# A change to a kernel

A Trainium2 kernel in raw Bass. Each change is traced through the code before it is run; then its result is given, and at the end why.

## The inputs

From the reference program:

~~~python
D_MODEL = 1024
BATCH = 1
SEQ = 256
DEPTH = 2
DEC_BATCH = 8
DEC_SEQ = 4
PAST_LEN = 2048
PAGE_SIZE = 128
POOL_WINDOWS = (2, 4, 8, 16)
N_POOL_GROUPS = len(POOL_WINDOWS)
POOL_GROUP = D_MODEL // 8
POOL_W = N_POOL_GROUPS * POOL_GROUP
POOL_STATE = max(POOL_WINDOWS) - 1
ATT_GROUPS = ((128, 1), (512, 4), (2048, 16))
N_ATT_GROUPS = len(ATT_GROUPS)
HEAD_DIM = 64
HEADS_PER_GROUP = D_MODEL // 128
N_ATT_HEADS = N_ATT_GROUPS * HEADS_PER_GROUP
GROUP_W = HEADS_PER_GROUP * HEAD_DIM
QKV_W = N_ATT_GROUPS * GROUP_W
ATT_OUT_W = GROUP_W
N_BRANCH = 2
IN_COLS = POOL_W + 3 * QKV_W + N_BRANCH * D_MODEL
Q_BLOCK = 128
ALIBI_MAX = 8.0
D_FF = ((8 * D_MODEL // 3 + 255) // 256) * 256
N_EXPERTS = 8
TOP_K = 2
D_FF_EXPERT = 7 * D_MODEL // 2
MOE_BLOCK_ROWS = 512
N_DENSE = (DEPTH + 1) // 2
N_MOE = DEPTH // 2
RMS_EPS = 1e-6
NEG_INF = -1e30
kernel_name = 'hybrid_pool_dilated_attn_decoder_step'
~~~

The reference program's inputs, by name, type and shape:

~~~text
x_prompt: float32 [1, 256, 1024]
x_sample: float32 [8, 4, 1024]
state_pool: float32 [2, 8, 15, 512]
cache_kv_g0: float32 [2, 8, 128, 2, 8, 64]
cache_kv_g1: float32 [2, 8, 512, 2, 8, 64]
cache_kv_g2: float32 [2, 8, 2048, 2, 8, 64]
norm_attn: float32 [2, 1024]
w_in: float32 [2, 1024, 7168]
q_norm: float32 [2, 64]
k_norm: float32 [2, 64]
w_pool: float32 [2, 4, 128, 128]
pool_scale: float32 [2, 512]
w_branch_pool: float32 [2, 512, 1024]
w_branch_attn: float32 [2, 512, 1024]
w_out: float32 [2, 1024, 1024]
norm_ffn: float32 [2, 1024]
w1_dense: float32 [1, 1024, 2816]
w3_dense: float32 [1, 1024, 2816]
w2_dense: float32 [1, 2816, 1024]
router_w: float32 [1, 1024, 8]
router_b: float32 [1, 8]
we_gate: float32 [1, 8, 1024, 3584]
we_up: float32 [1, 8, 1024, 3584]
we_down: float32 [1, 8, 3584, 1024]
~~~

## The kernel

This version passes the check below. Parts that the changes do not touch are left out, as marked.

~~~python
import numpy as np
from contextlib import ExitStack
import concourse.bass as bass
from concourse import mybir
from concourse.alu_op_type import AluOpType as ALU
F32 = mybir.dt.float32
I32 = mybir.dt.int32
U32 = mybir.dt.uint32
F32R = mybir.dt.float32r
ACT = mybir.ActivationFunctionType
AX = mybir.AxisListType
PART = 128
D = 1024
KT = D // PART
SEQ, DB, DS = 256, 8, 4
NS = DB * DS
T = SEQ + NS
LAYERS = 2
H, HD, G = 8, 64, 3
GW = H * HD
J = GW // PART
QKV = G * GW
HEADS = G * H
# ... lines 24 to 26 left out
IN_COLS = POOL_W + 3 * QKV + 2 * D
# ... lines 28 to 43 left out
HB = 2
BH = DB // HB
ROWS = BH * DS * H
# ... lines 47 to 51 left out
EA = (0, EW[0])
# ... lines 53 to 55 left out
SLOPES = np.exp2(-8.0 * np.arange(1, G * H + 1) / (G * H)).astype(np.float32).reshape(G, H)
def shape_constants():
# ... lines 58 to 61 left out
    keys = np.arange(SEQ)[None, :]
    for at, g, d in ((0, 0, 2 * p - keys), (SEQ, 0, 2 * p + 1 - keys), (2 * SEQ, 1, 2 * (p - f)), (2 * SEQ + PART, 2, 2 * (p - f))):
# ... lines 64 to 69 left out
    b, t, h = row // (DS * H), row // H % DS, row % H
    old = np.full((ROWS, G, PART), NEG)
    new = np.full((ROWS, HB, G, NS), NEG)
    key = np.arange(PART)
    kb, kt = np.arange(NS) // DS, np.arange(NS) % DS
    for g in range(G):
# ... lines 76 to 78 left out
        for half in range(HB):
            dn = t[:, None] - kt[None, :]
            ok = (kb[None, :] == b[:, None] + half * BH) & ((dn >= 0) if g == 0 else (dn == 0))
            new[:, half, g] = np.where(ok, -SLOPES[g][h][:, None] * dn, NEG)
    own = (np.arange(GW)[None, :] // HD == h[:, None])
    pick = (row[:, None] // H == np.arange(BH * DS)[None, :])
# ... lines 85 to 91 left out
def value_steps():
    out, v = [], 0
    for gate, n in enumerate(V_BEHIND):
        out.append(("G", gate))
# ... lines 96 to 99 left out
def chunk_kinds():
    steps = ["W" if kind == "G" else "C" for kind, _ in V_STEPS]
    return ["W"] * N_IN + ["C"] * (N_CACHE // 2) + steps + ["W"] * (KT + N_DENSE)
class Tally:
    def __init__(self, sem, layer, before=0):
        self.sem, self.layer, self.before = sem, layer, before
    def at(self, L, n):
        return self.before + L * self.layer + n
class Banks:
    def __init__(self):
        self.where, self.uses, self.turn = {}, [0] * 8, {}
    def put(self, name, pool=tuple(range(8))):
        n = self.turn.get(pool, 0)
# ... lines 113 to 117 left out
def prompt_units():
    return [(j, qt) for j in range(J) for qt in range(2)]
# ... lines 120 to 123 left out
K_STORES = [(g, tt) for g in range(G) for tt in range(3) if (g, tt) != (0, 0)]
def cache_tiles():
    out = [(0, b, 0, b, None) for b in range(BH)]
    for g in (1, 2):
        for t in range(DS):
            out += [(1 + DS * (g - 1) + t, b, g, b, t) for b in range(BH)]
    return out
TILES = cache_tiles()
# ... lines 132 to 143 stand in the diff
for _i in range(3):
    AFTER[16 + 2 * _i] = [("bc", 4 * _i + _x) for _x in range(4)]
    AFTER.setdefault(28 + 2 * _i, []).extend([("bc", 12 + 4 * _i + _x) for _x in range(4)])
ROW_TILES = {31: [("kt", 0), ("vt", 0)], 32: [("vt", 1)], 34: [("kt", 1)], 35: [("kt", 2), ("vt", 2)]}
for _n, _kinds in ROW_TILES.items():
    for _kind, _g in _kinds:
        AFTER.setdefault(_n, []).extend((_kind, _g, tt) for tt in range(3) if (_kind, _g, tt) != ("kt", 0, 0))
# ... lines 151 to 156 left out
def section_attention():
    js = [(("ssq", 0), None)]
    js += [(("u", c), None) for c in range(PG)]
    for n in range(36):
# ... lines 161 to 163 left out
        js += [(job, SIX) for job in AFTER.get(n, [])]
        if n == SCORES_AT:
            js += [(("S", 0, he), SUMS) for he in range(2)]
    for v in range(NU + 1):
        if v + 1 < NU:
            js += [(("S", v + 1, he), UPOOL) for he in range(2)]
# ... lines 170 to 173 left out
        if v < NU:
            js += [(("T", v, he), UPOOL) for he in range(2)]
    for half in range(HB):
        js.append((("ss", half), ST_BANKS))
        for n in range(0 if half else REST, NT):
# ... lines 179 to 181 left out
    js += [(("OS", half), O_BANKS) for half in range(HB)]
# ... lines 183 to 226 left out
        for job, pool in section:
# ... lines 228 to 231 left out
N_IN = (IN_COLS - 2 * D) // 256
N_CACHE = 2 * HB * (1 + 2 * BH)
N_MERGE = 3 * KT // 2 + KT // 2
N_ATT = N_IN + N_CACHE + N_MERGE
# ... lines 236 to 241 left out
    at, out, held = 0, [], []
# ... lines 243 to 249 left out
        at = (at + n) % UNITS_HELD
# ... lines 251 to 254 left out
C_CACHE, C_MERGE, C_UP, C_DOWN = N_IN, N_IN + N_CACHE, N_ATT, N_ATT + N_UP
# ... lines 256 to 266 left out
W_MERGE, W_BRANCH, W_OUT, W_UP, W_DOWN = N_IN, N_IN + KT, N_IN + 3 * KT // 2, NW_ATT, NW_ATT + N_UP
# ... lines 268 to 271 left out
DMAS = [1] * (N_IN + N_CACHE + KT) + [2] * (KT // 2) + [1] * (KT // 2 + N_DENSE)
# ... lines 273 to 275 left out
def build(nc, io):
# ... lines 277 to 284 left out
    with ctx:
        sem = lambda name: ctx.enter_context(nc.semaphore(name))
        low_part = ctx.enter_context(nc.sbuf_tensor("low_part", [PART, LOW], F32))
        high_part = ctx.enter_context(nc.sbuf_tensor("high_part", [PART, HIGH], F32))
        psum = ctx.enter_context(nc.psum_tensor("psum", [PART, 8, 512], F32))
        place = {"at": 0}
        def take(n, at=None):
            if at is None:
                at = place["at"]
                place["at"] = at + -(-n // 8) * 8
            return at
        def view(at, *shape):
            n = int(np.prod(shape))
            assert at + n <= LOW or LOW <= at and at + n <= LOW + HIGH, (at, n)
            flat = low_part[:, at:at + n] if at < LOW else high_part[:, at - LOW:at - LOW + n]
            if len(shape) == 1:
                return flat
            names = "abcd"[:len(shape)]
            kw = {names[i]: shape[i] for i in range(1, len(shape))}
            return flat.rearrange(f"p ({' '.join(names)}) -> p {' '.join(names)}", **kw)
# ... lines 305 to 310 left out
        def strided(base, skip, *dims):
            return bass.AP(base.tensor, base.offset + skip, [list(base.ap[0])] + [list(d) for d in dims])
        ring_at = take(RING * CH)
        ws_at = take(SRING * 2 * CH)
        xs_at = take(2 * KT * T)
        q_at = take(12 * T)
        k_at = take(12 * T)
        v_at = take(9 * 512)
        att_at = take(J * T)
        pool_at = take(PG * T)
        p_at = take(5 * 768)
        w_pool_at = take(PG * 128)
# ... lines 323 to 325 left out
        ident = view(take(128), 128)
        band = view(take(2 * QUAD), 2 * QUAD)
        dist = view(take(6 * 128), 6 * 128)
        inv_count = view(take(PG * 16), PG, 16)
        bias_old = view(take(G * 128), G, 128)
        bias_new = view(take(HB * G * NS), HB, G, NS)
        own_head = view(take(GW), GW)
        pick = view(take(BH * DS), BH * DS)
        const_end = place["at"]
        ones = view(take(128), 128)
        eps = view(take(1), 1)
        gains = view(take(LAYERS * N_GAIN), LAYERS * N_GAIN)
        gain = view(take(N_GAIN), N_GAIN)
        q_gain = view(take(1), 1)
        router = view(take(KT * NE), KT, NE)
# ... lines 341 to 347 stand in the diff
        strips_at = take(PG * UW)
# ... lines 349 to 357 stand in the diff
        xn = work
        xn_split = split_view("xn_split", xs_at, 2, KT, T)
        qT, kT = view(q_at, 12, T), view(k_at, 12, T)
        v_tok = view(v_at, 3, G, 512)
        attT = view(att_at, J, T)
        poolT = view(pool_at, PG, T)
        probs = [view(p_at + 512 * i, 512) for i in range(4)]
        probsT = [view(p_at + 512 * (4 + i), 512) for i in range(2)]
        head_sq = view(work_at, KT, T)
        vT = [view(work_at + 4 * (g % 2) * T, 4, T) for g in range(G)]
        window = [view(p_at + 768 * i, UW) for i in range(2)]
        first_mean = view(p_at + 768 * 2, 16)
# ... lines 370 to 374 left out
        q_all = view(strips_at, 12, BH, DS, H)
        q_one_at = strips_at + 12 * ROWS
        q_one = view(q_one_at, 2 * J, BH * DS, 32)
        assert 12 * ROWS + 2 * J * BH * DS * 32 <= place["at"] - strips_at
        s_probs = [view(p_at + 480 * i, G, 160) for i in range(HB)]
        sp_at = [p_at + 960, v_at]
        sp_all = [view(a, BH, DS * H) for a in sp_at]
        sp_one = [view(a + ROWS, 2, BH * DS, 32) for a in sp_at]
        sp_new = [view(a + ROWS + 1024, G, ROWS) for a in sp_at]
        o_own = view(p_at + 2496, GW)
        free_half = [(L * NW_LAYER + W_MERGE + 1) % SRING for L in range(LAYERS)]
        cacheT = [[view(ws_at + 2 * CH * free_half[L] + GW * i, J, 128) for i in range(CACHE_SLOTS)] for L in range(LAYERS)]
        gate = [view(q_at + T * i, T) for i in range(2 * KT)]
        prod = [view(q_at + T * (2 * KT + i), T) for i in range(4)]
        merged_split = [split_view("merged_high", att_at, KT, T), split_view("merged_low", p_at, KT, T)]
        assert pool_at == att_at + J * T
# ... lines 391 to 475 left out
        zeroed = Tally(sem("sample_tiles_zeroed"), 4)
        filled = Tally(sem("queries_placed"), 16 * HB)
# ... lines 478 to 491 left out
        scored = Tally(sem("cache_chunk_scored"), (NQ - 1) * HB)
        s_max = Tally(sem("s_max_ready"), HB)
        s_exp = Tally(sem("s_exp_ready"), HB)
        s_rden = Tally(sem("s_rden_ready"), HB)
        s_p = Tally(sem("s_probs_ready"), HB)
# ... lines 497 to 503 stand in the diff
        gap_done = sem("gap_exp_ready")
        flags_ready = sem("flags_ready")
        m_hot = sem("onehot_ready")
        x_hot = sem("extra_onehot_ready")
# ... lines 508 to 514 left out
            def ps(self, job):
                return psum[:, self.bank(job), :]
# ... lines 517 to 519 left out
            def wait_full(self, e, job):
                b, u = self.where[job]
                e.wait_ge(full[b], self.base(b) + u + 1)
# ... lines 523 to 551 left out
        def wait_cache_slot(e, L, S, m):
            q = m // BH - CACHE_SLOTS // BH
            if q >= 0:
                half, n = q // NQ, q % NQ
                if n == NQ - 1:
                    S.wait_full(e, ("ss", half))
# ... lines 558 to 562 left out
        def through_extras(e, item):
            e.wait_ge(flags_ready, 1)
            items = e.value_load(flags_i[0:1, 2, EXTRA - 1:EXTRA], min_val=NE, max_val=ITEMS)
            with e.If(items > NE):
                with e.Fori(0, EXTRA) as x:
                    flag = e.value_load(flags_i[0:1, 0, bass.ds(x, 1)], min_val=0, max_val=1)
# ... lines 569 to 574 stand in the diff
            for tt, (a, n) in enumerate(TT):
                src = io["x_prompt"][0, a:a + n, :] if tt < 2 else io["x_sample"].rearrange("b t d -> (b t) d")
                e.dma_start(x_raw[0:n, tt, :], src).then_inc(small_loaded, 16)
            e.dma_start(view(const_at, const_end - const_at), io["const_a"]).then_inc(small_loaded, 16)
            def send(L, c, parts):
# ... lines 580 to 587 left out
                for dst, src in parts:
                    e.dma_start(dst, src).then_inc(loaded[c % RING], 16)
            def columns(w, a):
                return w.rearrange("(k p) n -> p k n", p=PART)[:, :, a:a + 256]
            def send_attention(L):
                for c in range(N_IN):
                    send(L, c, [(view(slot(c), KT, 256), columns(io["w_in"][L], 256 * c))])
                def send_cache(c):
                    kv, half, n = CACHE_ORDER[c] // (HB * NQ), CACHE_ORDER[c] // NQ % HB, CACHE_ORDER[c] % NQ
                    b0 = half * BH
                    if n == 0:
                        src = io["cache_kv_g0"][L, b0:b0 + BH, :, kv].rearrange("b m h d -> m b (h d)")
                    else:
                        g, t = 1 + (n - 1) // DS, (n - 1) % DS
                        src = io[f"cache_kv_g{g}"][L, b0:b0 + BH].rearrange(
                            "b (m r) v h d -> m r b v (h d)", r=DIL[g])[:, t, :, kv]
                    send(L, c, [(view(slot(c), BH, 512), src)])
# ... lines 605 to 630 left out
            send_attention(0)
            send_dense()
            send_attention(1)
            e.wait_ge(lo_ready, NW)
            e.wait_ge(split_used, NW)
# ... lines 636 to 643 stand in the diff
                for c in range(N_EXPERT):
                    _, n, last_held = E_CHUNKS[c]
                    e.wait_ge(expert_used, seq * N_EXPERT + N_EXPERT + last_held + 1)
                    if c < 4 * KT:
                        g, b, k = c // (2 * KT), c // KT % 2, c % KT
                        dst, src = expert_chunk(c), io[("we_gate", "we_up")[b]][0, ex, 128 * k:128 * (k + 1), 4 * EA[g]:4 * EA[g] + n]
                    else:
                        i = c - 4 * KT
                        dst, src = expert_chunk(c).rearrange("p (f n) -> p f n", f=2), down[:, 2 * i:2 * i + 2, :]
                    e.dma_start(dst, src).then_inc(expert_loaded[c % E_SEMS], 16)
# ... lines 654 to 662 left out
        def _(e):
# ... lines 664 to 704 left out
            turn(pre.ps(("gain", 0))[:, 0:LAYERS * N_GAIN], gain_raw[0:LAYERS * N_GAIN, :], full[pre.bank(("gain", 0))])
            e.wait_ge(ones_set, 3)
            xn_parts = [xn_split[:, 0], xn_split[:, 1]]
            def attention(L):
# ... lines 709 to 724 left out
                def head_factors(c):
# ... lines 726 to 731 left out
                    for i in range(4):
                        p = slice(QUAD * i, QUAD * (i + 1))
                        mm(S.ps(("bc", c + i))[:, 0:T], v_tok[p, 0, 2, 128 * row:128 * (row + 1)],
                           head_rms[p, c // 12, :], True, True, full[S.bank(("bc", c + i))])
                def turn_rows(job, tile, a, n, count=4, strided=False):
                    S.wait_free(e, job)
                    for i in range(count):
                        turn(S.ps(job)[0:n, 128 * i:128 * (i + 1)],
                             tile_tokens(tile(i)[:, 0:SEQ], a // 128) if strided else tile(i)[:, a:a + n],
                             full[S.bank(job)] if i == count - 1 else None)
                def scores(v):
                    j, qt = UNITS[v]
                    for he in range(2):
                        S.wait_free(e, ("S", v, he))
                    for g in range(G):
                        at, w = BLOCK_AT[g], BLOCK_W[g]
                        for he in range(2):
                            p = slice(64 * he, 64 * he + 64)
                            keys = kT[p, 4 * g + j, 0:SEQ]
                            mm(S.ps(("S", v, he))[:, at:at + w], tile_tokens(qT[p, 4 * g + j, 0:SEQ], qt),
                               tile_tokens(keys, qt) if g else keys, True, True,
                               full[S.bank(("S", v, he))] if g == G - 1 else None)
                for c in range(PG):
                    column_tile(("u", c), c, xl_ready.at(L, 0) if c == 0 else None)
                for n in range(36):
# ... lines 757 to 759 left out
                    for job in AFTER.get(n, []):
# ... lines 761 to 764 left out
                        elif job == ("ut", 0):
                            S.wait_read(e, ("u", PG - 1))
                            turn_rows(job, lambda k: uflat[:, k, 16:16 + SEQ], SEQ - STATE, STATE)
# ... lines 768 to 775 left out
                        elif kind == "yp":
# ... lines 777 to 783 left out
                        else:
                            S.wait_read(e, ("zv", 4 * i + 3))
                            turn_rows(job, lambda k: vT[i][:, k, :], *TT[job[2]], strided=i > 0 and job[2] < 2)
# ... lines 787 to 789 left out
                def turn_probs(v):
                    for he in range(2):
                        job, u = ("T", v, he), 2 * v + he
# ... lines 793 to 800 left out
                def values(v):
# ... lines 802 to 804 left out
                    for he in range(2):
                        S.wait_read(e, ("T", v, he))
                    for i, (g, kt) in enumerate(((0, 0), (0, 1), (1, qt), (2, qt))):
                        for he in range(2):
                            h = 2 * j + he
                            mm(S.ps(job)[64 * he:64 * he + 64, 0:128], v_tok[:, kt, g, 64 * h:64 * h + 64],
                               probsT[he][:, 128 * i:128 * (i + 1)], i == 0, i == 3,
                               full[S.bank(job)] if (he, i) == (1, 3) else None)
                def cache_tile(kv, half, n):
                    where, i, g, b, t = TILES[n]
                    c = CACHE_CHUNK[(HB * kv + half) * NQ + where]
# ... lines 816 to 818 left out
                def release(n):
                    if n == NT - 1 or TILES[n + 1][0] != TILES[n][0]:
                        done.append(raw_used)
                def turn_cache(half, n):
# ... lines 823 to 825 left out
                    for j in range(J):
                        turn(S.ps(job)[:, 128 * j:128 * (j + 1)], tile[:, 128 * j:128 * (j + 1)],
                             full[S.bank(job)] if j == J - 1 else None)
                    release(n)
                def score_new(half):
                    job = ("ss", half)
                    S.wait_free(e, job)
                    e.wait_ge(filled.sem, filled.at(L, 16 * (half + 1)))
                    for g in range(G):
                        for j in range(J):
                            mm(S.ps(job)[:, 160 * g + 128:160 * (g + 1)],
                               q_all[:, 4 * g + j].rearrange("p b t h -> p (b t h)"), kT[:, 4 * g + j, SEQ:T],
                               g == 0 and j == 0, False, mixed=True)
                def score_chunk(q):
                    half, n0 = q // NQ, q % NQ * BH
                    job = ("ss", half)
                    for n in range(n0, n0 + BH):
                        S.wait_read(e, ("kT", half, n))
                    for j in range(J):
                        for n in range(n0, n0 + BH):
                            _, _, g, b, t = TILES[n]
                            inc = None
                            if (j, b) == (J - 1, BH - 1):
                                inc = full[S.bank(job)] if n == NT - 1 else scored.sem
                            qs = (q_all[:, j, b].rearrange("p t h -> p (t h)") if g == 0
                                  else q_one[:, 4 * (g - 1) + j, DS * b + t, :])
                            mm(S.ps(job)[32 * b:32 * b + 32, 160 * g:160 * g + 128], qs,
                               cacheT[L][(BH * q + b) % CACHE_SLOTS][:, j, :], False, (n0 + BH, j) == (NT, J - 1), inc, mixed=True)
                def turn_s_probs(half):
                    e.wait_ge(s_p.sem, s_p.at(L, half + 1))
                    for name, lo, n in (("pt", 0, 128), ("pn", 128, NS)):
                        job = (name, half)
                        S.wait_free(e, job)
                        for g in range(G):
                            turn(S.ps(job)[0:n, 128 * g:128 * (g + 1)], s_probs[half][:, g, lo:lo + n],
                                 full[S.bank(job)] if g == G - 1 else None)
                LAG = 2
# ... lines 863 to 869 stand in the diff
                    if m == NT + PT_AT:
                        turn_s_probs(0)
                for v in range(NU + 1):
                    if v + 1 < NU:
# ... lines 874 to 884 left out
                for m in range(REST, HB * NT + LAG):
                    cache_step(m)
                def gather_heads(half):
# ... lines 888 to 890 left out
                    for j in range(J):
                        mm(S.ps(job)[:, 16 * j:16 * (j + 1)], o_own[:, 128 * j:128 * (j + 1)], pick, True, True,
                           full[S.bank(job)] if j == J - 1 else None)
                def cache_values(v):
                    half = v // NQ
                    job = ("OS", half)
                    if v % NQ == 0:
# ... lines 898 to 900 left out
                        for g in range(G):
                            mm(S.ps(job), sp_new[half][0:NS, g, :], v_tok[0:NS, 2, g, :], g == 0, False, mixed=True)
                    for n in range(v % NQ * BH, (v % NQ + 1) * BH):
                        _, _, g, b, t = TILES[n]
                        tile = cache_tile(1, half, n)
                        p = sp_all[half][:, b, :] if g == 0 else sp_one[half][:, g - 1, DS * b + t, :]
                        last = n == NT - 1
# ... lines 908 to 968 left out
            def turn_tokens(name, src):
                for tt, (a, n) in enumerate(TT):
                    for hf in range(2):
                        job = (name, tt, hf)
                        P.wait_free(e, job)
                        for i in range(4):
                            turn(P.ps(job)[0:n, 128 * i:128 * (i + 1)], src[:, 4 * hf + i, a:a + n],
# ... lines 976 to 1020 left out
            def item(i, seq, kind):
                I = item_sec(seq, kind)
                ahead = kind in ("first", "steady")
                rows = xe_all[:, 0 if kind == "extra" else i]
# ... lines 1025 to 1035 left out
                def combine(name, tt):
                    for x in range(4):
                        I.wait_free(e, (name, tt, x))
                    for a in range(2):
                        for r in range(SB):
                            for x in range(4):
                                p, job, last = slice(QUAD * x, QUAD * (x + 1)), (name, tt, x), (a, r) == (1, SB - 1)
# ... lines 1043 to 1051 left out
                def four_columns(g, b, k):
# ... lines 1053 to 1055 left out
                    for r in range(SB):
# ... lines 1057 to 1059 left out
                        for x in range(4):
                            mm(I.ps(job)[QUAD * x:QUAD * (x + 1), 0:EW[g]], rows[:, k, QUAD * r:QUAD * (r + 1)], w[:, x, :],
# ... lines 1062 to 1122 left out
        def _(e):
            def copy(S, job, out, in_):
                S.wait_full(e, job)
                S.freed(e.activation(out, in_, ACT.Copy), job)
            def norm(L, S, i, w=None, after=None):
                for k in range(KT):
                    if after is not None:
                        after[0].wait_read(e, (after[1], k))
# ... lines 1131 to 1136 stand in the diff
                c, gw = C_OF[w], L * NW_LAYER + w
                wait_chunk(e, L, c)
                if gw >= SRING:
                    e.wait_ge(split_used, gw - SRING + 1)
                e.activation(w_split[gw % SRING][:, 0, :], view(slot(c), CH), ACT.Copy).then_inc(hi_ready, 1)
# ... lines 1142 to 1146 left out
            for name in ("norm_attn", "norm_ffn", "pool_scale"):
                src = io[name].rearrange("l (k p) -> (l k) p", p=PART)
                e.dma_start(gain_raw[at:at + src.shape[0], :], src).then_inc(gains_loaded, 16)
                at += src.shape[0]
            for name in ("q_norm", "k_norm"):
                for he in range(2):
                    e.dma_start(gain_raw[at:at + LAYERS, 64 * he:64 * he + 64], io[name]).then_inc(gains_loaded, 16)
                at += LAYERS
# ... lines 1155 to 1158 left out
            def attention(L):
# ... lines 1160 to 1172 left out
                for n in range(37):
                    if n % 2 == 0 and n // 2 + 3 < N_IN:
                        split_high(L, n // 2 + 3)
                    c = n - 1
                    if 0 <= c < 24:
# ... lines 1178 to 1181 left out
                        S.freed(e.activation(qT[:, c, :] if c < 12 else kT[:, c - 12, :], S.ps(("z", c))[:, 0:T], ACT.Copy),
                                ("z", c))
                    elif c >= 24:
                        v = c - 24
                        copy(S, ("zv", v), vT[v // 4][:, v % 4, :], S.ps(("zv", v))[:, 0:T])
# ... lines 1187 to 1189 left out
                    if c in (13, 25):
                        job = ("hs", (c - 13) // 12)
                        S.wait_full(e, job)
                        S.freed(e.activation(head_rms[:, job[1], :], S.ps(job)[:, 0:T], ACT.Sqrt,
                                             bias=eps[:, 0:1], scale=1.0 / HD), job)
                    for job in AFTER.get(c, []):
                        if job[0] == "vt":
                            _, g, tt = job
# ... lines 1198 to 1204 stand in the diff
                scale(0)
                scale(1)
                for v in range(NU + 1):
                    for he in range(2):
                        for m in step_tiles(v, he):
                            cache_copy(m)
                        if v + 1 < NU:
                            soften(2 * (v + 1) + he)
                    if v < NU:
                        for he in range(2):
                            copy(S, ("T", v, he), probsT[he], S.ps(("T", v, he)))
                    if v + 1 < ACT_SCALED:
                        for he in range(2):
                            scale(2 * (v + 1) + he)
                e.wait_ge(v_stored, 16 * len(K_STORES) * (L + 1))
                for m in range(REST, HB * NT):
                    cache_copy(m)
                    if m == NT + EXP_AT:
# ... lines 1223 to 1229 stand in the diff
                    split_high(L, W_MERGE + n + 1)
                    for x in range(2):
                        job = (f"g{n % 2}", n // 2 * 2 + x)
                        S.wait_full(e, job)
                        S.freed(e.activation(gate[2 * job[1] + n % 2], S.ps(job)[:, 0:T], ACT.Sigmoid), job)
# ... lines 1235 to 1239 left out
                    elif n == 2:
                        S.wait_read(e, ("yp", PG - 1))
# ... lines 1242 to 1258 left out
            def place_probs(e, L, S, half):
# ... lines 1260 to 1264 left out
                for g in (1, 2):
                    one = view(sp_at[half] + ROWS + 512 * (g - 1), 512)
                    r = e.activation(strided(one, 0, (128, BH), (32 + H, DS), (1, H)),
                                     ps[:, 128 * g:128 * (g + 1)].rearrange("p (b t h) -> p b t h", b=BH, t=DS), ACT.Copy)
# ... lines 1269 to 1298 left out
            for tt, (_, n) in enumerate(TT):
                for hf in range(2):
                    job = ("xt", tt, hf)
                    copy(P, job, x_tok[0:n, tt, 512 * hf:512 * (hf + 1)], P.ps(job)[0:n])
# ... lines 1303 to 1311 left out
            def evict_four(S, q, k):
                job = ("xa", q, k)
                copy(S, job, xe_all[:, 4 * q:4 * q + 4, k, :], S.ps(job)[:, 0:4 * SLOTS].rearrange("p (x s) -> p x s", x=4))
            for k in range(0, KT, 2):
                evict_four(P, 0, k)
            def item(i, seq, kind):
# ... lines 1318 to 1323 left out
                def hidden_turned(g, r):
                    job = ("ht", g, r)
                    copy(I, job, hT[:, r, EA[g]:EA[g] + EW[g]], I.ps(job)[:, 0:EW[g]])
# ... lines 1327 to 1345 left out
        def _(e):
            def copy(S, job, out, in_):
                S.wait_full(e, job)
                S.freed(e.tensor_copy(out, in_), job)
            def split_low(L, w):
                c, gw = C_OF[w], L * NW_LAYER + w
                e.wait_ge(hi_ready, gw + 1)
                s = w_split[gw % SRING]
                e.tensor_tensor(s[:, 1, :], view(slot(c), CH), s[:, 0, :].bitcast(F32), ALU.subtract).then_inc(lo_ready, 1)
            def norm(L, S, i, w=None, split=True):
                if w is not None:
                    split_low(L, w)
                S.wait_read(e, ("ssq", i))
                e.reciprocal(rstd, rms).then_inc(rstd_ready.sem, 1)
                e.wait_ge(rstd_ready.sem, rstd_ready.at(L, i + 1))
                for k in range(KT + 1):
                    if k < KT:
                        e.scalar_tensor_tensor(out=xn[:, k, :], in0=xT[:, k, :], scalar=gain[:, 8 * i + k:8 * i + k + 1],
                                               in1=rstd, op0=ALU.mult, op1=ALU.mult).then_inc(xn_ready.sem, 1)
# ... lines 1365 to 1381 left out
            for tt, (a, n) in enumerate(TT):
                for hf in range(2):
                    job = ("x", tt, hf)
                    copy(pre, job, xT[:, 4 * hf:4 * hf + 4, a:a + n],
                         pre.ps(job).rearrange("p (k t) -> p k t", k=4)[:, :, 0:n])
            copy(pre, ("gain", 0), gains, pre.ps(("gain", 0))[:, 0:LAYERS * N_GAIN])
            pre.wait_read(e, ("gain", 0))
            pre.wait_read(e, ("x", 2, 1))
            u_all = uflat[:, :, 16 + SEQ:].rearrange("p g (b s) -> p g b s", b=DB)
            def attention(L):
                S = att_sec(L)
                at = 0
                for count in (KT, KT, PG, 1, 1):
                    r = e.tensor_copy(gain[:, at:at + count], gains[:, LAYERS * at + L * count:LAYERS * at + (L + 1) * count])
                    at += count
# ... lines 1397 to 1400 left out
                if L == 0:
                    split_low(0, 0)
                norm(L, S, 0, 1)
                e.wait_ge(ones_set, 3 + L)
                for c in range(PG):
                    if c == 2:
                        split_low(L, 2)
# ... lines 1408 to 1410 left out
                    e.tensor_copy(uflat[:, c, 16:16 + SEQ], ps[:, 0:SEQ])
                    e.tensor_copy(u_new[:, c, :], ps[:, SEQ:T])
                    S.freed(e.tensor_copy(u_all[:, c, :, STATE:], ps[:, SEQ:T].rearrange("p (b t) -> p b t", b=DB)), job)
                def mean(g):
# ... lines 1415 to 1418 left out
                    e.scalar_tensor_tensor(out=pooled[:, g, 16:SEQ], in0=w[:, 32:16 + SEQ], scalar=1.0 / WINDOWS[g],
                                           in1=uflat[:, g, 32:16 + SEQ], op0=ALU.mult, op1=ALU.subtract)
                    e.scalar_tensor_tensor(
                        out=pooled[:, g, SEQ:T].rearrange("p (b t) -> p b t", b=DB),
                        in0=w[:, 16 + SEQ:UW].rearrange("p (b s) -> p b s", b=DB)[:, :, STATE:], scalar=1.0 / WINDOWS[g],
# ... lines 1424 to 1427 left out
                def biased(u):
                    v, he = u // 2, u % 2
                    j, qt = UNITS[v]
                    job, p = ("S", v, he), probs[u % 4]
                    S.wait_full(e, job)
                    for g in range(G):
                        at, w = BLOCK_AT[g], BLOCK_W[g]
                        table = SEQ * qt if g == 0 else 2 * SEQ + PART * (g - 1)
                        r = e.scalar_tensor_tensor(out=p[:, at:at + w], in0=dist[:, table:table + w],
                                                   scalar=-float(SLOPES[g, 2 * j + he]), in1=S.ps(job)[:, at:at + w],
                                                   op0=ALU.mult, op1=ALU.add)
                    S.freed(r, job)
                    S.wait_read(e, job)
                    e.tensor_reduce(stats[:, u:u + 1], p, AX.X, ALU.max, negate=True).then_inc(max_ready.sem, 1)
                def inverted(u):
                    e.wait_ge(exp_ready.sem, exp_ready.at(L, u + 1))
# ... lines 1444 to 1452 stand in the diff
                    if c in (13, 25):
                        half = (c - 13) // 12
                        S.wait_read(e, ("hs", half))
                        e.reciprocal(head_rms[:, half, :], head_rms[:, half, :]).then_inc(hrstd_ready.sem, 1)
                    for job in AFTER.get(c, []):
                        kind, i = job[0:2]
                        if kind == "bc":
                            S.wait_full(e, job)
                            S.wait_read(e, ("z", i))
                            t, g = (qT[:, i, :], q_gain) if i < 12 else (kT[:, i - 12, :], gain[:, N_GAIN - 1:N_GAIN])
                            S.freed(e.scalar_tensor_tensor(out=t, in0=t, scalar=g, in1=S.ps(job)[:, 0:T],
                                                           op0=ALU.mult, op1=ALU.mult), job)
                        elif job == ("ut", 0):
                            copy(S, job, utok[0][0:STATE, :], S.ps(job)[0:STATE])
                        elif job == ("ut", 1):
                            copy(S, job, utok[1][0:NS, :], S.ps(job)[0:NS])
# ... lines 1469 to 1472 left out
                                                  .rearrange("p (b s) -> p b s", b=DB))
                            S.freed(r, job)
                        elif kind == "yp":
                            S.wait_full(e, job)
# ... lines 1477 to 1493 stand in the diff
                for v in range(NU + 1):
                    for he in range(2):
                        if v + 1 < NU:
                            biased(2 * (v + 1) + he)
                        if he == 1 and v + 1 < NU:
                            inverted(2 * (v + 1))
                        for m in step_tiles(v, he):
                            cache_copy(m)
                    if v + 1 < NU:
                        inverted(2 * (v + 1) + 1)
                    if v >= 1:
                        j, qt = UNITS[v - 1]
                        copy(S, ("O", v - 1), tile_tokens(attT[:, j, 0:SEQ], qt),
                             S.ps(("O", v - 1))[:, 0:128])
                def softmax_bias(half):
                    job = ("ss", half)
                    S.wait_full(e, job)
                    s = S.ps(job)[:, 0:G * 160].rearrange("p (g k) -> p g k", g=G)
                    p = s_probs[half]
# ... lines 1513 to 1523 left out
                def new_probs(half):
                    copy(S, ("pn", half), sp_new[half][0:NS], S.ps(("pn", half))[0:NS, 0:G * 128].rearrange("p (g r) -> p g r", g=G))
                def own_columns(half):
                    S.wait_full(e, ("OS", half))
                    S.freed(e.tensor_tensor(o_own, own_head, S.ps(("OS", half)), ALU.mult), ("OS", half))
                def sample_out(half):
                    at = SEQ + 16 * half
                    copy(S, ("ex", half), attT[:, :, at:at + 16], S.ps(("ex", half))[:, 0:64].rearrange("p (j s) -> p j s", j=J))
# ... lines 1532 to 1537 stand in the diff
                        softmax_scale(0)
                    if m == NT + PT_AT + 1:
                        new_probs(0)
                    if m == HB * NT - 8:
                        split_low(L, W_MERGE)
                softmax_bias(1)
                softmax_scale(1)
                def branch_low(b, src):
                    e.wait_ge(bh_ready.sem, bh_ready.at(L, b + 1))
                    e.tensor_tensor(branch_split[b][:, 1], src, branch_split[b][:, 0].bitcast(F32), ALU.subtract)\
# ... lines 1548 to 1552 left out
                for n in range(KT):
# ... lines 1554 to 1557 left out
                    split_low(L, W_MERGE + n + 1)
# ... lines 1559 to 1566 left out
                for i in range(KT // 2):
                    split_low(L, W_BRANCH + i + 1)
# ... lines 1569 to 1578 left out
                            merge_low(c - 2)
                for c in (KT - 2, KT - 1):
                    merge_low(c)
                for i in range(KT // 2):
                    if W_OUT + i + 1 < NW_ATT + (L == 0):
# ... lines 1584 to 1591 stand in the diff
                for i in range(FT // 2):
                    if i >= 1:
                        split_low(0, W_UP + 2 * i + 1)
                    split_low(0, W_UP + 2 * i + 2)
                    for f in (2 * i, 2 * i + 1):
# ... lines 1597 to 1601 left out
                for w in range(W_DOWN + 1, NW_LAYER):
                    split_low(0, w)
                split_low(1, 0)
# ... lines 1605 to 1612 left out
            def token_low(tt, hf):
                n, job, cols = TT[tt][1], ("xnt", tt, hf), slice(512 * hf, 512 * (hf + 1))
# ... lines 1615 to 1626 left out
            for tt, (_, n) in enumerate(TT):
                copy(P, ("rl", tt), logits[0:n, tt, :], P.ps(("rl", tt))[0:n, 0:NE])
# ... lines 1629 to 1665 left out
            copy(P, ("cnt", 0), counts, P.ps(("cnt", 0))[:, 0:NE])
# ... lines 1667 to 1675 left out
            def evict_four(S, q, k):
                job = ("xa", q, k)
                copy(S, job, xe_all[:, 4 * q:4 * q + 4, k, :], S.ps(job)[:, 0:4 * SLOTS].rearrange("p (x s) -> p x s", x=4))
# ... lines 1679 to 1762 left out
        def _(e):
# ... lines 1764 to 1768 left out
            def attention(L):
# ... lines 1770 to 1773 left out
                e.dma_start(io["pool_sample"][L, :, 0:STATE - DS, :], io["state_pool"][L, :, DS:STATE, :]).then_inc(copied, 16)
# ... lines 1775 to 1777 left out
                for b in range(DB):
                    e.dma_start(io["pool_sample"][L, b, STATE - DS:STATE, :], utok[1][DS * b:DS * (b + 1), :])\
# ... lines 1780 to 1782 left out
                for g in range(PG):
                    src = uflat[:, g, :]
                    if g >= 1:
                        e.wait_ge(mean_ready.sem, mean_ready.at(L, 2 * g))
                    for s in range(g + 1):
                        lo, back = 2 ** (s + 1) - 1, 2 ** s
                        dst = window[n % 2]
                        e.tensor_tensor(dst[:, lo:UW], src[:, lo:UW], src[:, lo - back:UW - back], ALU.add)\
                            .then_inc(win_ready.sem, 1)
                        n += 1
                        e.wait_ge(win_ready.sem, win_ready.at(L, n))
                        src = dst
                i = 0
                for n in sorted(ROW_TILES):
# ... lines 1797 to 1803 stand in the diff
                            store_rows(L, g, tt, 1, v_tok[:, tt, g, :], v_stored)
                S.wait_read(e, ("vt", 2, 2))
                e.memset(view(strips_at, 12 * ROWS + 2 * J * BH * DS * 32), 0.0).then_inc(zeroed.sem, 1)
                def scale(u):
# ... lines 1808 to 1828 stand in the diff
                e.wait_ge(v_stored, 16 * len(K_STORES) * (L + 1))
                for a in sp_at:
                    e.memset(view(a + ROWS, 1024), 0.0).then_inc(zeroed.sem, 1)
# ... lines 1832 to 1839 stand in the diff
                    for b in range(2):
                        S.wait_read(e, (("pb", "ab")[b], c))
                    e.tensor_tensor(merged[:, c, :], prod[(2 * c) % 4], prod[(2 * c + 1) % 4], ALU.add)\
                        .then_inc(merged_ready.sem, 1)
# ... lines 1844 to 1846 left out
            def store_rows(L, g, tt, kv, rows, signal):
                a, n = TT[tt]
                if kv == 1 and g and tt < 2:
                    dst = io[f"kv{g}_prompt"][L, 0, :, kv].rearrange("(a r) h d -> r a (h d)", r=2)[tt]
                elif tt == 2:
                    dst = io[f"kv{g}_sample"][L].rearrange("b t v h d -> (b t) v (h d)")[:, kv]
                else:
                    keep = min(SPAN[g], SEQ)
                    a -= SEQ - keep
                    dst = io[f"kv{g}_prompt"][L, 0, a:a + n, kv].rearrange("t h d -> t (h d)")
                e.dma_start(dst, rows[0:n, :]).then_inc(signal, 16)
# ... lines 1858 to 1871 left out
_OUTS = [("y_prompt", (1, SEQ, D)), ("y_sample", (DB, DS, D)), ("pool_prompt", (LAYERS, 1, STATE, POOL_W)),
         ("pool_sample", (LAYERS, DB, STATE, POOL_W))]
for _g in range(G):
    _OUTS += [(f"kv{_g}_prompt", (LAYERS, 1, min(SPAN[_g], SEQ), 2, H, HD)), (f"kv{_g}_sample", (LAYERS, DB, DS, 2, H, HD))]
def kernel(**inputs):
# ... lines 1877 to 1882 left out
    io = {n[3:]: nc.dram_tensor(n, a.shape, mybir.dt.from_np(a.dtype), kind="ExternalInput").ap() for n, a in arrays.items()}
    for name, shape in _OUTS:
        io[name] = nc.dram_tensor("out_" + name, shape, F32, kind="ExternalOutput").ap()
# ... lines 1886 to 1888 left out
~~~

## The check

Each version is built for the chip and then run in the instruction-level simulator with its race detector on. The run must end, and the outputs must be finite and agree with the reference within bounds. A version can fail by a data race, a semaphore race, a deadlock, NaN or inf, wrong values, a read of memory that it has not written, or a refusal by the build. The simulator fills memory that was never written with NaN and refuses most reads of bytes that still belong to an earlier tile. The race detector takes semaphore waits and drains, with what follows from them, as order. Queue order serves between TensorE's matmuls and transposes, except in the row-tile case below; on another engine it does not order a compute instruction's write after an earlier compute instruction's read, whatever the distance. It also counts as data races, when nothing orders them, two engines on one PSUM bank and 32-partition quadrant, reads included; two matmuls from different row tiles of one tiling mode into one bank and quadrant; and two Pool instructions in which different Q7 cores both read or both write the same 16 partitions, the cores being counted from each operand's start partition. A wait on an engine's compute instruction covers its earlier compute instructions. Most reads of SBUF or PSUM bytes last written under another tensor's name are refused, padding included.

## Change 1, to the kernel above

~~~diff
--- before.py
+++ after.py
@@ -132,12 +132,16 @@
 NT = len(TILES)
 NQ = NT // BH
 CACHE_SLOTS = 8
+def copied_by_act(m):
+    left = HB * NT - m
+    return left in (8, 7, 6, 5, 4, 2) or left > 11 and m % 2 == 0
 FIRST_STEP = 2
 def step_tiles(v, part):
     at = BH * (v - FIRST_STEP) + 2 * part
     return [m for m in (at, at + 1) if 0 <= m < NT]
 REST = step_tiles(NU, 1)[-1] + 1
 SCORES_AT = 34
+K_HOMES = 4
 MAX_AT, EXP_AT, SCALE_AT, PT_AT = 3, 6, 9, 14
 EX0_GATE = 4
 AFTER = {5: [("ut", 0)], 7: [("ut", 1)], 9: [("st", 0)], 27: [("yp", c) for c in range(PG)]}
@@ -341,7 +345,7 @@
         router_bias = view(take(NE), NE)
         stats = view(take(48), 48)
         k_tok_at = take(2 * 512)
-        k_tok = view(k_tok_at, 2, 512)
+        k_tok = [view(k_tok_at + 512 * i, 512) for i in range(2)]
         xT_at = take(KT * T)
         xT = view(xT_at, KT, T)
         UW = 16 + SEQ + DB * (STATE + DS)
@@ -349,9 +353,11 @@
         uflat = view(strips_at, PG, UW)
         work_at = take(KT * T)
         work = view(work_at, KT, T)
-        head_rms = view(take(2 * T), 2, T)
-        rms = view(take(T), T)
-        rstd = view(take(T), T)
+        head_rms_at = take(2 * T)
+        head_rms = view(head_rms_at, 2, T)
+        rms_at = take(2 * T)
+        rms, rstd = view(rms_at, T), view(rms_at + T, T)
+        k_tok += [view(rms_at, 512), view(head_rms_at, 512)]
         place["at"] = max(place["at"], strips_at + 12 * ROWS + 2 * J * BH * DS * 32)
         assert place["at"] <= LOW + HIGH, place["at"]
         w_split = [split_view(f"w_split{i}", ws_at + 2 * CH * i, 2, CH) for i in range(SRING)]
@@ -497,7 +503,7 @@
         merged_ready = Tally(sem("merged_ready"), KT)
         u_stored = sem("u_rows_stored")
         v_stored = sem("v_rows_stored")
-        k_stored = [sem(f"k_stored{i}") for i in range(2)]
+        k_stored = [sem(f"k_stored{i}") for i in range(K_HOMES)]
         copied = sem("state_copied")
         y_stored = sem("y_stored")
         route = sem("routing_steps")
@@ -569,6 +575,17 @@
                     seq = e.value_load(flags_i[0:1, 1, bass.ds(x, 1)], min_val=NE, max_val=ITEMS - 1)
                     with e.If(flag > 0):
                         item(x, seq, "extra")
+        def place_queries(e, half, he):
+            at = SEQ + 16 * half
+            p = slice(64 * he, 64 * he + 64)
+            for j in range(J):
+                h = 2 * j + he
+                src = qT.rearrange("p (g j) t -> p g j t", g=G)[p, :, j, at:at + 16]
+                e.tensor_copy(q_all.rearrange("p (g j) b t h -> p g j (b t) h", g=G)[p, :, j, :, h], src)\
+                    .then_inc(filled.sem, 1)
+                one = view(q_one_at, 2 * J * BH * DS * 32)[p, :]
+                e.tensor_copy(strided(one, j * BH * DS * 32 + h, (J * BH * DS * 32, 2), (128, BH), (32 + H, DS)),
+                              src[:, 1:G].rearrange("p g (b t) -> p g b t", b=BH)).then_inc(filled.sem, 1)
         block = ctx.enter_context(nc.Block())
         @block.sync
         def _(e):
@@ -636,8 +653,8 @@
             e.wait_ge(v_stored, LAYERS * 16 * len(K_STORES))
             e.wait_ge(u_stored, LAYERS * 16 * U_STORES)
             e.wait_ge(copied, LAYERS * 16)
-            for i in range(2):
-                e.wait_ge(k_stored[i], LAYERS * 16 * (len(K_STORES) // 2))
+            for i in range(K_HOMES):
+                e.wait_ge(k_stored[i], LAYERS * 16 * (len(K_STORES) // K_HOMES))
             e.dma_start(view(moe_const_at, 128 * (1 + SB) + 3), io["const_m"]).then_inc(moe_small, 16)
             def send_item(ex, seq):
                 down = io["we_down"][0, ex].rearrange("(f p) n -> p f n", p=PART)
@@ -863,7 +880,7 @@
                 def cache_step(m):
                     if m < HB * NT:
                         turn_cache(m // NT, m % NT)
-                    if m in (LAG, NT + LAG):
+                    if m in (LAG, NT + LAG + BH - 1):
                         score_new(m // NT)
                     if m >= LAG and (m - LAG) % BH == BH - 1:
                         score_chunk((m - LAG) // BH)
@@ -1131,6 +1148,8 @@
                     e.activation(work[:, k, :], xT[:, k, :], ACT.Square).then_inc(sq_ready.sem, 1)
                 if w is not None:
                     split_high(L, w)
+                if i == 1:
+                    e.wait_ge(k_stored[2], 16 * (len(K_STORES) // K_HOMES) * (L + 1))
                 S.wait_full(e, ("ssq", i))
                 S.freed(e.activation(rms, S.ps(("ssq", i))[:, 0:T], ACT.Sqrt, bias=eps[:, 0:1], scale=1.0 / D), ("ssq", i))
             def split_high(L, w):
@@ -1198,7 +1217,7 @@
                             count = TT[tt][1]
                             copy(S, job, v_tok[0:count, tt, g, :], S.ps(job)[0:count])
                 def cache_copy(m):
-                    if m % 2 == 0:
+                    if copied_by_act(m):
                         wait_cache_slot(e, L, S, m)
                         copy(S, ("kT", m // NT, m % NT), cacheT[L][m % CACHE_SLOTS], S.ps(("kT", m // NT, m % NT))
                              .rearrange("p (j m) -> p j m", j=J))
@@ -1223,7 +1242,7 @@
                         sample_exp(e, L, 0)
                     if m == NT + PT_AT + 2:
                         place_probs(e, L, S, 0)
-                    if m == HB * NT - 9:
+                    if m == HB * NT - 11:
                         split_high(L, W_MERGE)
                 sample_exp(e, L, 1)
                 for n in range(KT):
@@ -1444,9 +1463,10 @@
                     e.reciprocal(stats[:, 32 + u:33 + u], stats[:, 16 + u:17 + u]).then_inc(rden_ready.sem, 1)
                 rows = 0
                 for n in range(37):
-                    if n % 2 == 0 and n // 2 + 3 < N_IN:
+                    c = n - 1
+                    pooled_first = ("yp", 0) in AFTER.get(c, [])
+                    if n % 2 == 0 and n // 2 + 3 < N_IN and not pooled_first:
                         split_low(L, n // 2 + 3)
-                    c = n - 1
                     if c == SCORES_AT + 1:
                         inverted(0)
                         inverted(1)
@@ -1477,17 +1497,19 @@
                             S.freed(e.tensor_scalar(poolT[:, i, :], S.ps(job)[:, 0:T], gain[:, 16 + i:17 + i], None, ALU.mult), job)
                         elif kind == "kt":
                             count = TT[job[2]][1]
-                            if rows >= 2:
-                                e.wait_ge(k_stored[rows % 2], 16 * (L * (len(K_STORES) // 2) + rows // 2))
-                            copy(S, job, k_tok[0:count, rows % 2, :], S.ps(job)[0:count])
+                            if rows >= K_HOMES:
+                                e.wait_ge(k_stored[rows % K_HOMES], 16 * (L * (len(K_STORES) // K_HOMES) + rows // K_HOMES))
+                            copy(S, job, k_tok[rows % K_HOMES][0:count], S.ps(job)[0:count])
                             rows += 1
+                    if pooled_first:
+                        split_low(L, n // 2 + 3)
                     if c in MEAN_AT:
                         mean(MEAN_AT.index(c))
                     if c == SCORES_AT:
                         biased(0)
                         biased(1)
                 def cache_copy(m):
-                    if m % 2 == 1:
+                    if not copied_by_act(m):
                         wait_cache_slot(e, L, S, m)
                         copy(S, ("kT", m // NT, m % NT), cacheT[L][m % CACHE_SLOTS], S.ps(("kT", m // NT, m % NT))
                              .rearrange("p (j m) -> p j m", j=J))
@@ -1532,6 +1554,9 @@
                 e.wait_ge(v_stored, 16 * len(K_STORES) * (L + 1))
                 for m in range(REST, HB * NT):
                     cache_copy(m)
+                    if m == NT + MAX_AT - 1:
+                        S.wait_full(e, ("ss", 0))
+                        place_queries(e, 1, 1)
                     if m == NT + MAX_AT:
                         softmax_bias(0)
                     if m == NT + SCALE_AT:
@@ -1584,8 +1609,8 @@
                         split_low(L, W_OUT + i + 1)
                     add_to_x(S, "wo", (2 * i, 2 * i + 1))
                 wait_x(S, "wo")
-                for i in range(2):
-                    e.wait_ge(k_stored[i], 16 * (len(K_STORES) // 2) * (L + 1))
+                for i in range(K_HOMES):
+                    e.wait_ge(k_stored[i], 16 * (len(K_STORES) // K_HOMES) * (L + 1))
             def ffn():
                 S = dense_sec
                 norm(0, S, 1, W_UP + 1)
@@ -1797,7 +1822,7 @@
                     for kind, g, tt in (job for job in AFTER[n] if job[0] in ("kt", "vt")):
                         if kind == "kt":
                             S.wait_read(e, ("kt", g, tt))
-                            store_rows(L, g, tt, 0, k_tok[:, i % 2, :], k_stored[i % 2])
+                            store_rows(L, g, tt, 0, k_tok[i % K_HOMES], k_stored[i % K_HOMES])
                             i += 1
                         elif (g, tt) != (0, 0):
                             S.wait_read(e, ("vt", g, tt))
@@ -1808,21 +1833,10 @@
                     e.wait_ge(rden_ready.sem, rden_ready.at(L, u + 1))
                     e.tensor_scalar(probs[u % 4], probs[u % 4], stats[:, 32 + u:33 + u], 1.0,
                                     ALU.mult, ALU.mult).then_inc(p_ready.sem, 1)
-                def place_queries(half, he):
-                    at = SEQ + 16 * half
-                    p = slice(64 * he, 64 * he + 64)
-                    for j in range(J):
-                        h = 2 * j + he
-                        src = qT.rearrange("p (g j) t -> p g j t", g=G)[p, :, j, at:at + 16]
-                        e.tensor_copy(q_all.rearrange("p (g j) b t h -> p g j (b t) h", g=G)[p, :, j, :, h], src)\
-                            .then_inc(filled.sem, 1)
-                        one = view(q_one_at, 2 * J * BH * DS * 32)[p, :]
-                        e.tensor_copy(strided(one, j * BH * DS * 32 + h, (J * BH * DS * 32, 2), (128, BH), (32 + H, DS)),
-                                      src[:, 1:G].rearrange("p g (b t) -> p g b t", b=BH)).then_inc(filled.sem, 1)
-                    e.wait_ge(filled.sem, filled.at(L, 16 * half + 8 * he + 8))
                 e.wait_ge(zeroed.sem, zeroed.at(L, 1))
                 for he in range(2):
-                    place_queries(0, he)
+                    place_queries(e, 0, he)
+                    e.wait_ge(filled.sem, filled.at(L, 8 * he + 8))
                 for u in range(2 * ACT_SCALED, 2 * NU):
                     scale(u)
                 S.wait_read(e, ("O", NU - 1))
@@ -1832,8 +1846,7 @@
                 e.memset(stats[:, 46:47], 0.0).then_inc(zeroed.sem, 1)
                 e.wait_ge(zeroed.sem, zeroed.at(L, 4))
                 S.wait_full(e, ("ss", 0))
-                place_queries(1, 0)
-                place_queries(1, 1)
+                place_queries(e, 1, 0)
                 for c in range(KT):
                     if c == 0:
                         S.wait_full(e, ("ss", 1))
~~~

### Trace

1. The hunks, in order:
   - `copied_by_act(m)` is a new split of cache tiles between ScalarE and VectorE; `K_HOMES = 4` is new.
   - `k_tok` becomes a list: two old 512-wide homes, then `view(rms_at, 512)` and `view(head_rms_at, 512)`.
   - `head_rms`, `rms` and `rstd` get named offsets, with `rms` and `rstd` in one `take(2 * T)`.
   - `k_stored` becomes four semaphores.
   - `place_queries(e, half, he)` becomes shared and loses its final wait on `filled`.
   - The sync queue waits on four `k_stored`.
   - `score_new(1)` moves from `NT + LAG` to `NT + LAG + BH - 1`.
   - ScalarE `norm` waits on `k_stored[2]` when `i == 1`.
   - ScalarE `cache_copy` uses the new predicate; its `split_high(L, W_MERGE)` moves from 63 to 61.
   - VectorE delays one `split_low` behind the `yp` jobs.
   - VectorE `kt` copies use four homes; VectorE `cache_copy` uses the new predicate.
   - VectorE issues `place_queries(e, 1, 1)` at `m == NT + MAX_AT - 1`.
   - The attention tail waits on four `k_stored`.
   - Pool stores from `k_tok[i % K_HOMES]`.
   - Pool keeps half 0 and `place_queries(e, 1, 0)`.

2. Cache split. `TILES` has 4 + 2·4·4 = 36 entries, so NT = 36, NQ = 9, HB·NT = 72. ScalarE copies even m while left > 11, that is m < 61, then left 8, 7, 6, 5, 4, 2 (m = 64 to 68 and 70). VectorE tests `not copied_by_act(m)`, so m = 61, 62, 63, 69, 71 are its own. Every tile has exactly one copier. Each copier still calls `wait_cache_slot`, and `score_chunk` waits on each `("kT", half, n)` by job. Whatever engine the job's release signal belongs to is decided in left-out lines, but the job is named and copied once.

3. `score_new(1)` at m = 36 + 2 + 3 = 41. There (m − 2) % 4 = 3, so `score_chunk(9)` runs in the same step, after `score_new`. Chunk 9 is half 1, n0 = 0, the first of its half. The bank's opening matmul (`g == 0 and j == 0`) still precedes every accumulation. Step 37 issues `score_chunk(8)`, which completes `("ss", 0)`.

4. Can the moved placement deadlock? VectorE at m = 38 waits for `("ss", 0)`, whose last matmul PE issues at step 37, needing copies only up to tile 35. PE waits for `filled.at(L, 32)` only at step 41. VectorE has nothing there that needs step 41 first, and Pool's `place_queries(e, 1, 0)` waits on `("ss", 0)` too. No cycle appears in the printed lines.

5. `filled`: Pool's half 0 posts 16, waiting at 8 and 16. Could VectorE's 8 posts meet those waits early? VectorE posts only after `S.wait_full(e, ("ss", 0))`, which follows PE's wait for 16, so all of Pool's first 16 are in. The removed wait for 32 on Pool: PE waits for 32 in `score_new(1)`, and Pool waits for `("ss", 1)` at c == 0 before going on to the next layer. Layer 1's counts start from a settled 32. Closed.

6. Placement data. Half 1, he = 1 writes partitions 64 to 127 of `q_all` and `q_one`; Pool's he = 0 writes 0 to 63. They are disjoint. The half-0 queries have been consumed, since both wait for `("ss", 0)`. `gate` later overwrites `qT`, but PE passes `filled` 32 before issuing the merge. SBUF `tensor_copy` with one source is legal on VectorE.

7. Delayed `split_low`: `("yp", 0)` is in `AFTER[27]`, so c = 27, n = 28, chunk 17, with N_IN = 20. It now follows the `yp` copies in the same trip. By `W` order chunk 17 serves later columns than 27; the PE column lines are left out, so this is not pressed further.

8. `k_tok` reuse by VectorE. `K_STORES` has 8 members: rows 0, 1 at c = 31, rows 2, 3, 4 at c = 34, rows 5, 6, 7 at c = 35. Row 4 waits for `k_stored[0]` ≥ 16·(2L + 1), row 7 for `k_stored[3]` likewise. That matches two stores per home per layer, one in flight at a time. `head_rms` is last read by the `bc` matmuls at `AFTER[32]`, and row 3 comes after a later PE job, so the first write to home 3 is ordered.

9. What else covers homes 2 and 3? PG = 4 and UW = 16 + 256 + 8·19 = 424, so in floats from `strips_at`: strips 0 to 1696, `work` 1696 to 4000 (8·288), `head_rms` 4000 to 4576, `rms` 4576 to 5152. All sizes are multiples of 8. The queries region is 12·128 + 2·4·16·32 = 1536 + 4096 = 5632 floats from the same start. Home 2 occupies 4576 to 5088 and home 3 occupies 4000 to 4512. Both lie wholly inside the queries region, in `q_one`.

10. Who writes that region next? Pool: `e.memset(view(strips_at, 12 * ROWS + 2 * J * BH * DS * 32), 0.0)`. Directly before it stand the row-store loop and `S.wait_read(e, ("vt", 2, 2))`. The loop's last trip, n = 35, waits for each `kt` copy, then issues `store_rows(..., k_tok[i % K_HOMES], k_stored[i % K_HOMES])` for i = 5, 6, 7, then stores `vt` rows. Rows 6 and 7 leave from homes 2 and 3.

11. Is there a wait on those stores' completion before the memset? The printed loop contains only `wait_read` calls, on PSUM evictions. `("vt", 2, 2)` is ScalarE's copy into `v_tok`; it says nothing about a DMA. VectorE waited for rows 2 and 3 through `k_stored`, but for rows 6 and 7 nobody waits until the attention tail, or `norm` with `i == 1`, both far later. Later `v_stored` waits concern other transfers and also follow the memset. The Trainium skill's DMA page makes the completion semaphore at its full count the ordering a kernel has, so issuing the DMA from Pool earlier does not order its read before Pool's own memset.

12. Before the change both homes were at `k_tok_at`, outside the memset, so no such wait was needed. The new homes put two DMA reads (rows 6 and 7, 288 − 256 = 32 partitions for a sample tile, 128 for a prompt tile) against an unordered 128-partition write. It occurs in layer 0 already. A store that read late would also send zeros to `kv2_prompt` or `kv2_sample`, but the unordered pair itself is reported first.

13. Weighing: the cache split, the moved `score_new`, the `filled` counts and the shared placement hold up. The fault is homes 2 and 3 inside the zeroed region without a `k_stored` wait on Pool. It exists on every schedule as an unordered pair. The forecast is a data race between the K-row store DMAs and Pool's memset.

Verdict before the run: it fails with a data race (chance of passing: 4 in 100).

### Result

The version failed with a data race.

~~~text
RaceCondition: Single-core race (core 0)
WRITE(high_part) without proper synchronization with prior op READ(high_part) that updates k_stored2 to 32, but this WRITE only waited on k_stored2 >= 16. The prior op is SDMA packets on SWDGE queue 0 (qPoolDynamic) engines 0,1,2,3,4,5,6,7,8,9,10,11,12,13,14,15 (#24 on engine 0).
Prior Instruction I-22751 :  PL DMACopy wait:S[psum_free1]>=17 out=[dt.float32@out_kv2_prompt_set+131072:[[1024, 128], [1, 512]]] in=[dt.float32@high_part_set+10368:[[11984, 128], [1, 512]]] queue=qPoolDynamic mode=Copy oob_is_err=True cce_op=AluOpType.bypass single_packet=False ant_dge_precooked=False  update:S[k_stored2]+=16
Current Instruction I-22761 :  PL Memset wait:S[psum_free5]>=16 out=[dt.float32@high_part_set+5792:[[11984, 128], [1, 5632]]] mode=Const constant=0  update:S[sample_tiles_zeroed]++1
~~~

## Trying a fix

Step 11 found it. The read at 10368 lies 4576 floats past the memset's 5792: home 2, row 6, raising k_stored2 to 32; the memset inherits only row 2's 16. Home 3 has the same gap. Pool must wait for both full layer counts before its memset.

~~~diff
--- before.py
+++ after.py
@@ -1829,4 +1829,6 @@
                             store_rows(L, g, tt, 1, v_tok[:, tt, g, :], v_stored)
                 S.wait_read(e, ("vt", 2, 2))
+                for home in range(2, K_HOMES):
+                    e.wait_ge(k_stored[home], 16 * (len(K_STORES) // K_HOMES) * (L + 1))
                 e.memset(view(strips_at, 12 * ROWS + 2 * J * BH * DS * 32), 0.0).then_inc(zeroed.sem, 1)
                 def scale(u):
~~~

Each home takes two stores per layer, so the waits ask for 32 in layer 0 and 64 in layer 1, all issued by Pool beforehand; they cannot starve. Homes 0 and 1 lie outside the memset. Query placement and later writers of that region follow the memset through zeroed and filled. What remains is a fault hidden behind this one, likely only in left-out lines, such as the chunk order behind the earlier split_high. Chance of passing: 90 in 100.

The patched version passed the check.

The pass confirms that waiting for the full counts on homes 2 and 3 orders the last K-row stores before Pool's memset; the patched version was not run on a chip. It cures the fault and keeps the whole change. It gives up any overlap of the stores of rows 6 and 7 with the memset. Both waits went in together, so no run shows by itself that the one on home 3 is needed; that rests on the code. Homes outside the cleared range would be another mend.

## Why change 1 failed

A DMA's read needs order before an engine's later write of its source bytes, such as a wait on the DMA's full completion count or what follows from such a wait; issuing both from Pool does not order them. The rule is the message's, and the Trainium skill's DMA page has it too. Before the change both homes lay at `k_tok_at`, outside the cleared range. A chip could be harmed too: a late store read would send zeros to `kv2_prompt` (not run).

The trace in hindsight. Steps 9 to 11 decided it: the layout sum, then the missing wait. Their numbers hold on a recount, as do the tile split of step 2 and the chunk steps 37 and 41 of step 3. The first result settles that row 6's store was unordered against the memset. For row 7 the code gives the same reading, but no message names it and no run tested it alone. Step 7 rested on left-out PE lines and step 2 partly on left-out release lines. The patched version keeps both edits, along with the moved `score_new` and the shared `place_queries`, so together they pass this check.

To carry over. When a staging buffer for DMA stores moves into reused scratch, add up which later writes cover its new bytes, and find what orders the last store before each, such as a wait on its completion count; waits that recycle the buffer cover only the earlier stores.
